# A change to a kernel

A Trainium2 kernel in raw Bass. Each change is traced through the code before it is run; then its result is given, and at the end why.

## The inputs

From the reference program:

~~~python
D_MODEL = 2048
BATCH = 1
SEQ = 256
DEPTH = 2
GRID_W = 64
CTX_LEN = 256
N_EVEN = (DEPTH + 1) // 2
N_ODD = DEPTH // 2
POOL_WINDOWS = (2, 4, 8, 16)
N_POOL = 4
POOL_W = D_MODEL // 2
POOL_GROUP = POOL_W // N_POOL
RWKV_W = D_MODEL // 2
RWKV_HEAD = 64
RWKV_HEADS = RWKV_W // RWKV_HEAD
LORA_W = 64
GN_EPS = 64e-5
ATT_HEADS = 16
HEAD_DIM = D_MODEL // ATT_HEADS
KV_HEADS = 4
GROUP = ATT_HEADS // KV_HEADS
ATT_W = ATT_HEADS * HEAD_DIM
KV_W = KV_HEADS * HEAD_DIM
AXIS_DIM = HEAD_DIM // 2
ROPE_THETA = 10000.0
Q_BLOCK = 128
EV_GATE_W = POOL_W + RWKV_W
EV_IN = POOL_W + 3 * RWKV_W + 4 * LORA_W + EV_GATE_W
EV_SPLITS = (POOL_W, POOL_W + RWKV_W, POOL_W + 2 * RWKV_W, POOL_W + 3 * RWKV_W,
             POOL_W + 3 * RWKV_W + 2 * LORA_W, POOL_W + 3 * RWKV_W + 4 * LORA_W)
OD_IN = ATT_W + 2 * KV_W + ATT_W
DEEPNORM_ALPHA = (2 * DEPTH) ** 0.25
DEEPNORM_BETA = (8 * DEPTH) ** -0.25
DEPTH_2 = 1
N_MEM = 256
D_MIX = D_MODEL
GROUP_W = D_MIX // 4
GLA_HEADS = 4
def setup_inputs(seed=0):
    out = dict(first_inputs(seed))
    for name, value in second_inputs(seed + 1).items():
        if name != "x":
            out[name + "_2"] = value
    return out
def setup_inputs(seed=0):
    import zlib
    import numpy as np
    out = dict(_drawn_inputs(seed))
    spreads = {}
    factors = {'c_ctx': 2.729,
     'mod_b': 8.0,
     'pool_scale': 8.0,
     'rw_mu_lora': 4.712,
     'rw_w2': 8.0,
     'rw_a0': 8.0,
     'rw_k_k': 8.0,
     'rw_k_a': 7.379,
     'rw_gn_g': 8.0,
     'rw_gn_b': 8.0,
     'q_norm_g': 8.0,
     'k_norm_g': 8.0,
     'gla_gk_b_2': 5.535,
     'gla_norm_g_2': 8.0,
     'hy_ffn_b1_2': 8.0,
     'hy_ffn_b2_2': 7.44,
     'hy_sin_freq_2': 8.0,
     'grp_norm_g_2': 4.238,
     'mem_norm_g_2': 8.0,
     'final_norm_g_2': 2.741}
    for name, (base, spread) in spreads.items():
        noise = np.random.default_rng([zlib.crc32(name.encode()), seed]).standard_normal(out[name].shape)
        drawn = base * np.exp(spread * noise) if base else spread * noise
        out[name] = __import__('jax').numpy.asarray(drawn.astype(out[name].dtype))
    for name, factor in factors.items():
        out[name] = (out[name] * factor).astype(out[name].dtype)
    return out
~~~

## The kernel

This version passes the check below. Parts that the changes do not touch are left out, as marked.

~~~python
from contextlib import ExitStack
import numpy as np
import concourse.bass as bass
from concourse import mybir
F32 = mybir.dt.float32
F32R = mybir.dt.float32r
ALU = mybir.AluOpType
ACT = mybir.ActivationFunctionType
AXX = mybir.AxisListType.X
P = 128
D = 2048
KT = D // P
T = 256
# ... lines 14 to 36 left out
W2_K, W2_V, W2_G, W2_LR, W2_F, W2_H, W2_S = 256, 512, 1024, 1536, 1568, 2080, 3616
def _pack(parts):
    at, cols, off = {}, [], 0
    for name, a in parts:
        a = np.asarray(a, np.float64)
        full = np.zeros((P, a.shape[1]))
        full[: a.shape[0]] = a
        at[name] = (off, a.shape[1])
# ... lines 45 to 69 left out
def constants_pool():
    t = np.arange(T)
    rows = []
    for w in POOL_WINDOWS:
        lo, hi = np.clip(t - w // 2, 0, T), np.clip(t - w // 2 + w, 0, T)
        rows.append(np.tile(1.0 / (hi - lo), (P, 1)))
# ... lines 76 to 109 left out
    tt = pos / np.float32(T)
# ... lines 111 to 133 left out
for _n, _, _w in VECS:
# ... lines 135 to 151 left out
MUL, ADD, SUB, POW = ALU.mult, ALU.add, ALU.subtract, ALU.pow
# ... lines 153 to 163 left out
        self.ap, self.at, self.end = ap, base, end
    def take(self, n):
        a, self.at = self.at, self.at + n
        assert self.at <= self.end, (self.at, self.end)
        return self.ap[:, a:a + n]
# ... lines 169 to 173 left out
    def at(self, *name):
        return self.named.get(name) or self.unknown(name)
# ... lines 176 to 179 left out
    def then_inc(self, sem, n):
        return self
class Eng:
    def __init__(self, e, table, sem):
        self.e, self.table, self.sem, self.had, self.tail = e, table, sem, {}, None
    def on(self, sem):
        self.sem = sem
    def n(self, *names, sem=None, by=1):
        s = sem or self.sem
        c = self.table.counts[s] = self.table.counts.get(s, 0) + by
        for name in names:
            self.table.named[name] = (s, c)
        if sem is None:
            self.tail = (s, c)
        return self.table.sems.get(s), by
    def here(self, *name):
        self.table.named[name] = self.tail
    def last(self):
        return self.tail
    def wait_ge(self, sem, count):
        if self.e is not None and self.had.get(sem, 0) < count:
            self.had[sem] = count
            self.e.wait_ge(self.table.sems[sem], count)
    def tt(self, o, a, b, op):
        return Nothing() if self.e is None else self.e.tensor_tensor(o, a, b, op)
# ... lines 205 to 212 left out
    def zero(self, o):
        return Nothing() if self.e is None else self.e.memset(o, 0.0)
# ... lines 215 to 226 left out
    def act(self, o, a, f, scale=1.0, bias=0.0, accum=None):
        if self.e is None:
            return Nothing()
        if accum is not None:
            return self.e.activation(o, a, f, bias=bias, scale=scale, accum_out=accum)
        return self.e.activation(o, a, f, bias=bias, scale=scale)
    def mm(self, o, l, r, start, stop):
        return Nothing() if self.e is None else self.e.matmul(o, l, r, start=start, stop=stop)
    def tr(self, o, a, ident):
        return Nothing() if self.e is None else self.e.transpose(o, a, ident)
# ... lines 237 to 240 left out
        self.slot, self.use, self.base, self.m, self.n, self.after = slot, use, base, m, n, after
        self.name = (slot, use)
class Group:
    def __init__(self, act_, kt, tiles, w, c0, n, kind, args, done, is_feats, order):
        self.act, self.kt, self.tiles, self.w, self.c0, self.n = act_, kt, tiles, w, c0, n
        self.kind, self.args, self.done, self.feats = kind, args, done, is_feats
        self.order = order or list(range(0, kt, 4))
        self.banks = None
    def row(self, k):
        return self.order[k // 4] + k % 4
class Sum:
    def __init__(self, c0, kind, *args):
        self.c0, self.kind, self.args, self.bank = c0, kind, args, None
# ... lines 254 to 276 left out
        self.r, self.v, self.kp, self.t1 = (t(256) for _ in range(4))
        self.AR = t(512).rearrange("p (c a t) -> p c a t", c=2, a=2)
# ... lines 279 to 282 left out
        self.S = [t(64), t(64)]
# ... lines 284 to 292 left out
        self.LR, self.KR = hc(o[:, 0:512]), hc(o[:, 512:1024])
# ... lines 294 to 299 left out
        self.G, self.DI, self.Q = q(2048), q(2304), q(2560)
        self.y, self.yc, self.ysq = q(2816), q(3072), q(3328)
# ... lines 302 to 311 left out
    def cols(self, k, tl=None):
# ... lines 313 to 318 left out
    def cols(self, k, tl=None):
# ... lines 320 to 323 left out
def layout(nc, ctx, I, out):
    M = Memory()
    M.I, M.out = I, out
    def sb(name, n):
        return ctx.enter_context(nc.sbuf_tensor(name, [P, whole(n)], F32))
# ... lines 329 to 332 left out
    M.bank = [ctx.enter_context(nc.psum_tensor(f"bank{i}", [P, 512], F32))[:] for i in range(2)]
    lanes = [ctx.enter_context(nc.psum_tensor(f"lane{i}", [P, 1536], F32))[:] for i in range(2)]
    M.bank += [a[:, 512 * i:512 * i + 512] for a in lanes for i in range(3)]
    M.pair = [a[:, 0:1024].rearrange("p (b n) -> p b n", b=2) for a in lanes]
    M.cm = sb("cm", cm_np.shape[1])[:, 0:cm_np.shape[1]]
    M.vec = sb("vec", NVEC)[:, 0:NVEC]
    M.vx = sb("vx", 16)[:, 0:16]
    M.smod = sb("smod", KT * 32)[:]
    M.smv = M.smod.rearrange("p (k s) -> p k s", s=32)
    M.mrows = sb("mrows", 512)[:]
    M.modv = sb("modv", 192)[:]
    M.omu = sb("omu", 48)[:, 0:48]
    M.gnb = sb("gnb", 8)[:, 0:8]
    M.small = sb("small", 64)[:]
    M.st2 = sb("st2", 64)[:]
    M.ring = sb("ring", RING * PIECE)[:]
# ... lines 349 to 359 left out
    at = lambda o, n: arena[:, o:o + n]
# ... lines 361 to 364 left out
    M.R, M.at = R, at
    def C(name, rows=P):
        a, n = cm_at[name]
        return M.cm[0:rows, a:a + n]
    M.C = C
    M.ident, M.nh = C("ident"), C("neghalf")
    M.SI = [M.cm[:, cm_at[f"sc{d}"][0]:cm_at[f"sc{d}"][0] + 128] for d in range(2)]
    M.vcol = lambda name, i: M.vec[:, VEC_AT[name][0] + i:VEC_AT[name][0] + i + 1]
    M.v0 = lambda n, w: M.vec[:, VEC_AT[n][0]:VEC_AT[n][0] + w]
    M.w0h, M.a0h, M.omka, M.ps_h = M.small[:, 0:16], M.small[:, 16:32], M.small[:, 32:40], M.small[:, 48:56]
    M.mv = [M.modv[:, 96 * l:96 * l + 96].rearrange("p (f s) -> p f s", s=2) for l in range(2)]
    M.mb = [M.vec[:, VEC_AT["mod_b"][0] + 48 * l:VEC_AT["mod_b"][0] + 48 * l + 48] for l in range(2)]
# ... lines 377 to 379 left out
    M.modcol = modcol
    sp = Space(arena, 0, free_words)
    M.h0 = Pair("h0", sp.take(KT * SEQ2), sp.take(KT * SEQ2), KT, R)
    M.hT = M.h0.x
    mark_mix = KT * SEQ2 + 8 * SEQ2
    M.mix_r = at(KT * SEQ2, 8 * SEQ2).rearrange("p (k t) -> p k t", k=8)
    M.lora = [sp.take(256).rearrange("p (j n) -> p j n", j=2) for _ in range(2)]
    lraw = sp.take(2 * 516)
    M.tw, M.ta = sp.take(512), sp.take(512)
    seg2 = lambda ap: ap.rearrange("p (s t) -> p s t", s=2)
    M.wd_p, M.ad_p = seg2(lraw[:, 0:516]), seg2(lraw[:, 516:1032])
    M.rkv = [[seg2(sp.take(516)) for _ in range(3)] for _ in range(2)]
    M.sg = [sp.take(512) for _ in range(2)]
    M.o_d = [lraw[:, 0:512], lraw[:, 512:1024]]
    lanes_at = sp.at
    M.lane = [Lane(sp.take), Lane(sp.take)]
# ... lines 396 to 400 left out
    M.stretch = stretch
    M.stage = [sp.take(512) for _ in range(2)]
    M.spill = nc.dram_tensor("spill", [16, P, 512], F32, kind="Internal").ap()
    M.spill_mix = nc.dram_tensor("spill_mix", [8, P, 512], F32, kind="Internal").ap()
    assert sp.at <= XR, (sp.at, XR)
    M.parts = [(R(at(XR + i * PIECE, PIECE // 2)), R(at(XR + i * PIECE + PIECE // 2, PIECE // 2))) for i in range(3)]
    sp.at = mark_mix
    M.mix_p = sp.take(8 * SEQ2).rearrange("p (k t) -> p k t", k=8)
    M.x_tm = sp.take(4 * D).rearrange("p (t n) -> p t n", t=4)
    mark_pool = sp.at
    M.cpool = sp.take(cp_np.shape[1])
    M.cnt = [M.cpool[:, cp_at[f"cnt{g}"][0]:cp_at[f"cnt{g}"][0] + T].unsqueeze(1).to_broadcast([P, 2, T]) for g in range(4)]
    M.poolw = sp.take(2048).rearrange("p (g k n) -> p g k n", g=4, k=2)
    lo_at = [mark_mix + k * SEQ2 if k < 8 else KT * SEQ2 + (k - 8) * SEQ2 for k in range(KT)]
    M.mix = Tiles("mix", [at(lo_at[k], SEQ2) for k in range(KT)], [at(k * SEQ2, SEQ2) for k in range(KT)], R)
    PADW = 272
    M.edges = sp.take(24 * PADW).rearrange("p (s t) -> p s t", s=24)
    M.apad = [M.edges[:, 2 * i:2 * i + 2, :] for i in range(8)]
    M.sums = [[M.edges[:, 16 + 4 * j + 2 * i:18 + 4 * j + 2 * i, :] for i in range(2)] for j in range(2)]
    M.sgp = at(0, 8 * 512).rearrange("p (f t) -> p f t", f=8)
    assert sp.at + 2048 <= XR
    M.pooled = [[seg2(sp.take(512)) for _ in range(2)] for _ in range(2)]
    sp = Space(arena, mark_pool, XR)
    M.lng, M.lnb = sp.take(D), sp.take(D)
    M.dtmp = sp.take(512)
    lnst = sp.take(128)
    sp.at = XK + 2 * D + 3 * 2048
    M.gbc = [sp.take(D) for _ in range(2)]
    M.lnq = [lnst[:, 32 * tl:32 * tl + 32] for tl in range(4)]
    half_of = lambda side: lambda o: at(o + T * (1 - side), T)
    lat, ctx_ = half_of(LAT), half_of(CTX)
    M.h1l = Tiles("h1l", [lat(o) for o in lo_at], [lat(k * SEQ2) for k in range(KT)], R)
    M.h1c = Tiles("h1c", [ctx_(o) for o in lo_at], [ctx_(k * SEQ2) for k in range(KT)], R)
    M.xk = M.x_tm[:, 2:4, :]
    sp = Space(arena, XK + 2 * D, XR)
    M.ksb = sp.take(4 * 512).rearrange("p (t n) -> p t n", t=4)
    M.vsb = sp.take(4 * 512).rearrange("p (t n) -> p t n", t=4)
    M.kT = sp.take(4 * 512).rearrange("p (h t) -> p h t", h=4)
    qsb_ = sp.take(2 * D)
    M.qsb = qsb_.rearrange("p (t n) -> p t n", t=2)
    M.rtmp = [sp.take(512) for _ in range(3)]
# ... lines 442 to 458 left out
    def X_(name, k=None, rows=P):
        a, n = cx_at[name]
        return cx[0:rows, a:a + n] if k is None else cx[:, a + k * T:a + (k + 1) * T]
# ... lines 462 to 465 left out
    gp = Space(arena, GAP, GAP + 4096)
# ... lines 467 to 475 stand in the diff
    M.gx4 = [M.gx[:, T * i:T * i + T] for i in range(4)]
# ... lines 477 to 548 left out
def order_of_work():
    order = []
    def step(*s):
        order.append(s)
    fillings = [0] * NBANK
    def bank(turn):
        b = turn.next()
        fillings[b] += 1
        return b, fillings[b] - 1
# ... lines 558 to 569 left out
    pair_turns = [[Turn([2]), Turn([3])], [Turn([5]), Turn([6])]]
    unit_turns = [Turn([4]), Turn([7])]
    st_turn, aux = Turn([0, 1, 2, 3, 4]), Turn([5, 6, 7])
# ... lines 573 to 635 left out
    def unit(d, hp, seg):
# ... lines 637 to 663 left out
        yield "solve"
        by, bs = bank(t), pair()
        step("QY", d, n, 0, by)
        step("GH", d, n, bs)
        yield "GH"
        step("QY", d, n, 1, by)
        step("QY", d, n, 2, by)
        yield "QY"
# ... lines 672 to 684 stand in the diff
    mod_todo = [(l, g, k0) for l, g in [(0, g) for g in range(8, 12)] + [(1, g) for g in range(12)] for k0 in range(0, KT, 4)]
    mod_pieces = []
# ... lines 687 to 770 left out
    def rows(act_, kt, tiles, w, c0, n, kind, args=(), done=None, order=None):
        return Group(act_, kt, tiles, w, c0, n, kind, args, done, False, order)
# ... lines 773 to 779 left out
    def stream(groups, turn, first=(0, 0)):
        stretches = [(g, k0, i >= first[0] or k0 >= first[1]) for i, g in enumerate(groups)
                     for k0 in range(0, g.kt, 2 * min(g.kt, PIECE // 2 // g.n))]
        count = 0
        for g, k0, _ in sorted(stretches, key=lambda s: s[2]):
            g.turn = turn
            hk = min(g.kt, PIECE // 2 // g.n)
            m2 = min(2 * hk, g.kt - k0)
            for h in range(0, m2, hk):
                u = Unit(g, k0 + h, min(hk, m2 - h), h, h + hk >= m2)
                u.whole = (k0, m2)
                waiting.append(u)
                count += 1
        def run():
            for _ in range(count):
                prime(min(3, len(waiting)))
                u = waiting.pop(0)
                ahead[0] -= 1
                unit_products(u)
                for _ in range(CHORES[u.group.act == "h1a"]):
                    if chores and next(chores[0], 0) == 0:
                        chores.pop(0)
                yield 1
        return run()
# ... lines 804 to 984 left out
    weave(norm_turned("h1c", [0, 1], aux), fill, 1.15)
    step("h1_done")
    for n in range(4):
        while n not in ready:
            if next(fill, None) is None:
# ... lines 990 to 996 stand in the diff
    step("norm1")
    step("mark", "block2")
    def normed(dst, src, gain, turn, after, summed=False):
        for tl in range(2):
            step("rms", dst, src, tl, after, summed)
            yield
        for ft in range(0, KT, 2):
            step("rms_turned", dst, ft, gain, bank(turn), after)
            yield
    drain(normed("hF0", "xk", 0, turn_all, ("norm1",), summed=True))
# ... lines 1007 to 1009 left out
    drain(to_gla)
# ... lines 1011 to 1204 left out
def sync_program(sp, M, order):
    I = M.I
# ... lines 1207 to 1209 left out
    def load(name, o, a):
        sp.dma(o, a).then_inc(*sp.n((name,), sem=f"ld_{name}", by=16))
# ... lines 1212 to 1214 left out
    def load_piece(pc, w, l, k0, c0):
# ... lines 1216 to 1220 left out
        sp.dma(dst, w_src(src, k0, pc.m, c0, pc.n)).then_inc(*sp.n(("loaded", *pc.name), sem=f"ring_{pc.slot}", by=16))
    def load_xT(q):
        load(f"xT{q}", M.hT[:, 4 * q:4 * q + 4, :], I["k_xT"][:, 4 * q:4 * q + 4, :])
    def load_blocks(pc, k0, m, cols):
        if pc.after:
            sp.wait_ge(*sp.table.at(*pc.after))
        for i, c0 in enumerate(cols):
            dst = M.stretch(pc.base + i * m * P, m * P).rearrange("p (k n) -> p k n", k=m)
            sp.dma(dst, w_src(I["ev_w_in"], k0, m, c0, P)).then_inc(*sp.n(("loaded", *pc.name), sem=f"ring_{pc.slot}", by=16))
    def spill_mix(hp):
        sp.wait_ge(*sp.table.at("mixr", hp))
        sp.dma(M.spill_mix[hp], M.sg[hp % 2]).then_inc(*sp.n(("mix_out", hp), sem=f"mix_out{hp % 2}", by=16))
    def ev_done():
        sp.wait_ge(*sp.table.at("ev_done"))
        for hp in range(HPS - 1):
            sp.wait_ge(*sp.table.at("mix_out", hp))
            load(f"mixb{hp}", M.mix_r[:, hp, :], M.spill_mix[hp])
    def load_lora(hp):
        if hp >= 2:
            for e in ENGINES:
                sp.wait_ge(*sp.table.at("rkv_free", hp - 2, e))
        for j, nm in enumerate(("rw_w2", "rw_a2")):
            sp.dma(M.lora[hp % 2][:, j, :], I[nm][:, hp * P:hp * P + P]) \
                .then_inc(*sp.n(("lora", hp), sem=f"ld_lora{hp % 2}", by=16))
    def load_pool():
        fence("first")
        for f in range(8):
            sp.wait_ge(*sp.table.at("spilled", 2 * f))
# ... lines 1249 to 1251 left out
            if f % 2:
                load(f"poolw{f // 2}", M.poolw[:, f // 2], I["pool_w"][0, f // 2].rearrange("(k p) n -> p k n", p=P))
                for i in (f - 1, f):
                    sp.wait_ge(*sp.table.at("spilled", 2 * i + 1))
# ... lines 1256 to 1264 left out
    def rope_load():
        fence("pool")
        load("crope", M.crope, I["k_rope"])
        load("qg", M.qg, row(I["q_norm_g"][0]))
        load("kg", M.kg, row(I["k_norm_g"][0]))
    def load_ln1():
        fence("att")
        load("ln1g", M.lng1, row(I["ln_g"][1]))
        load("ln1b", M.lnb1, row(I["ln_b"][1]))
    def load_mix():
# ... lines 1275 to 1281 stand in the diff
        load("hw1", M.w1[0:33, :], I["hy_ffn_w1_2"][0])
        load("hw2", M.w2[0:64, :], I["hy_ffn_w2_2"][0])
        for i in range(2):
            load(f"hw3{i}", M.w3s[i][0:64, :], I["hy_ffn_w3_2"][0][:, 1024 * i:1024 * i + 1024])
        load("dec", M.dec, row(I["hy_decay_2"].rearrange("a b c d -> (a b c d)")))
# ... lines 1287 to 1291 left out
    def finish(tl):
        for h in range(2):
            sp.wait_ge(*sp.table.at("result", tl, h))
            c = slice(1536 * h, 1536 + 512 * h)
            sp.dma(M.out[0, tl * P:tl * P + P, c], M.xk[:, tl, c]).then_inc(*sp.n(("stored",), sem="stored", by=16))
        if tl == 1:
            sp.wait_ge(*sp.table.at("stored"))
# ... lines 1299 to 1303 left out
def tensor_program(pe, M, order):
    at, C, ident = pe.table.at, M.C, M.ident
    def fresh(b):
        if b[1]:
            pe.wait_ge(*at("free", b[0], b[1] - 1))
# ... lines 1309 to 1316 left out
    def turn4(b, tiles, *waits):
        fresh(b)
        for w in waits:
            pe.wait_ge(*at(*w))
        for j, a in enumerate(tiles):
            i = pe.tr(M.bank[b[0]][:, j * P:j * P + P], a, ident)
        i.then_inc(*pe.n(("full", *b)))
# ... lines 1324 to 1336 left out
    def mod_col(l, g, b):
        fresh(b)
        pe.wait_ge(*at("cm"))
        pe.wait_ge(*at("mod_row", l, g))
# ... lines 1341 to 1343 left out
    def ev_times(u, j):
# ... lines 1345 to 1350 left out
        pe.wait_ge(*at("h0", k // 4))
# ... lines 1352 to 1379 left out
    def kk_sum(d, n, b):
        pe.wait_ge(*at("kk_sq", d, n))
        head_sums(b, M.lane[d].sq, C("ones_bd")[:, 0:P:64], "kk_sum", d, n)
    def spread(s, b):
        for c in range(2):
            i = pe.tr(M.bank[b[0]][:, c * P:c * P + P], s.rs[:, c * P:c * P + P], ident)
        i.then_inc(*pe.n(("full", *b)))
    def keys(d, n, b):
        pe.wait_ge(*at("kk_rs", d, n))
        spread(M.lane[d], b)
    half = lambda h: slice(64 * h, 64 * h + 64)
# ... lines 1391 to 1397 stand in the diff
        fresh(bp[1])
        pe.wait_ge(*at("A", d, n))
        pe.wait_ge(*at("B", d, n))
        for c, h, q in tiles:
            t = slice(c * P + 64 * q, c * P + 64 * q + 64)
            pe.mm(M.bank[bp[h][0]][half(q), c * 64:c * 64 + 64], s.AR[half(h), c, 0, half(q)], s.B[half(h), t], True, True)
# ... lines 1404 to 1408 left out
    def KR(d, n, h, b):
# ... lines 1410 to 1421 left out
    def double(d, n, i, bp):
# ... lines 1423 to 1446 left out
    def KV(d, n, b):
        s = M.lane[d]
        fresh(b)
        pe.wait_ge(*at("KR", d, n))
# ... lines 1451 to 1455 left out
    def turn_BK(d, n, b):
        s = M.lane[d]
        turn4(b, [s.BDf[:, 0:P], s.BDf[:, P:2 * P], s.KDf[:, 0:P], s.KDf[:, P:2 * P]], ("KD", d, n))
    def solve(d, n, b):
# ... lines 1460 to 1468 left out
    def QY(d, n, k, b):
# ... lines 1470 to 1473 left out
        else:
            pe.wait_ge(*at("QY", d, n, k - 1))
# ... lines 1476 to 1493 left out
        i.then_inc(*pe.n(("full", *b) if k == 2 else ("QY", d, n, k)))
# ... lines 1495 to 1503 left out
    def GH(d, n, bs):
# ... lines 1505 to 1511 left out
    def state(d, n, i, by, bs):
# ... lines 1513 to 1517 left out
        pe.wait_ge(*at("Q", d, n))
# ... lines 1519 to 1525 left out
            m.then_inc(*pe.n(("S_mm", d, n, i)))
# ... lines 1527 to 1543 stand in the diff
    def combine(hp):
        pe.here("rkv_free", hp, "pe")
    def first_done():
        pe.on("pe_rest")
    def times_w(u):
        g = u.group
        hi, lo = (a[:, 0:u.m * g.n].rearrange("p (k n) -> p k n", k=u.m) for a in M.parts[u.part])
        if u.k == 0:
            for b in g.banks:
                fresh(b)
        pe.wait_ge(*at("w", u.number))
        end = u.k + u.m == g.kt
        for j in range(u.m):
            k = u.k + j
            for b, f in zip(g.banks, g.tiles):
                pair, tl = (("h1c", f) if f < 2 else ("h1l", f - 2)) if g.act == "h1a" else (g.act, f)
# ... lines 1560 to 1569 stand in the diff
                    o = M.bank[b[0]][:, 0:g.n]
                pe.mm(o, l_hi, r_hi, k == 0, False)
# ... lines 1572 to 1611 left out
    def scores(n, h, qt, b):
# ... lines 1613 to 1616 left out
    def p_turned(h, kt2, b):
# ... lines 1618 to 1620 left out
    def values(n, h, b):
# ... lines 1622 to 1628 left out
    def attended():
        pe.here("fence", "att", "pe")
    def rms(dst, src, tl, after, summed):
        pe.here("at_rms", dst, tl)
# ... lines 1633 to 1645 stand in the diff
        if i == 0:
            pe.here("gl", i, "pe")
# ... lines 1648 to 1654 stand in the diff
        pe.wait_ge(*at("gl_kd", i))
        for h in range(2):
# ... lines 1657 to 1660 left out
        turn4(b2, [M.kd[:, 0:P], M.kd[:, P:2 * P]])
    def gl_states(d, hp, i, b):
        fresh(b)
        pe.wait_ge(*at("gl_kt", i))
        pe.wait_ge(*at("gla_ready", "act"))
        pe.wait_ge(*at("gla_ready", "dve"))
# ... lines 1667 to 1672 left out
    def gl_out(d, hp, i, h, c, b):
# ... lines 1674 to 1682 left out
    def to_mix(what, gain, j, b):
        src, waits = {"gla": (M.oacc, [("gl_fin", 1)]), "fnet": (M.fo, [("fo", 0), ("fo", 1)]),
                      "hyena": (M.Yr, [("hy_fin", 0), ("hy_fin", 1)])}[what]
        turn4(b, [src[:, tl, (j + i) * P:(j + i + 1) * P] for i in range(2) for tl in range(2)], *waits)
# ... lines 1687 to 1783 left out
        pe.here("ff", "pe")
    def load_fg():
# ... lines 1786 to 1794 stand in the diff
        if s[0] in take:
            take[s[0]](*s[1:])
def vector_program(v, M, order):
    at = v.table.at
# ... lines 1799 to 1806 left out
    def full(b):
        v.wait_ge(*at("full", *b))
    def own():
        v.wait_ge(*v.last())
    def start():
        v.on("dve_even")
        v.zero(M.smod).then_inc(*v.n())
# ... lines 1814 to 1824 left out
    def mod_col(l, g, b):
# ... lines 1826 to 1834 left out
    def h0(q):
# ... lines 1836 to 1840 left out
        for ft in range(4 * q, 4 * q + 4):
            v.wait_ge(*at("h0_hi", ft))
            v.tt(M.h0.lo[ft], M.hT[:, ft, :], M.h0.hi[ft], SUB).then_inc(*v.n(("h0", q)))
    def ev_split(u):
# ... lines 1845 to 1849 left out
    def lora_shift():
# ... lines 1851 to 1862 left out
    def gate_in(hp, b):
# ... lines 1864 to 1866 left out
    def shift(d, n, b):
# ... lines 1868 to 1880 left out
        v.scan(s.bc[:, ::st], M.C("scan"), s.lw[:, ::st]).then_inc(*v.n())
# ... lines 1882 to 1895 left out
    def kk_sum(d, n, b):
        s, hp = M.lane[d], n // 2
        v.wait_ge(*at("ag", d, n))
        v.ts(s.t1, s.ag, M.vcol("k_a", hp), M.omka[:, hp:hp + 1], MUL, ADD).then_inc(*v.n())
        own()
        v.tt(s.kp, s.k, s.t1, MUL).then_inc(*v.n(("kp", d, n)))
    def keys(d, n, b):
# ... lines 1903 to 1907 left out
        v.stt(s.AR[:, :, 0, :], c2(s.kk), -1.0, c2(s.E3[1]), MUL, MUL).then_inc(*v.n(("A", d, n)))
# ... lines 1909 to 1916 left out
    def P_LR(d, n, bp):
# ... lines 1918 to 1922 left out
        v.tt(s.Z[0][:, :, :, 2, :].rearrange("p c h n -> p h c n"), by_hc(M.pair[d][:, :, 0:P]),
             M.C(f"lc{d}").unsqueeze(1).unsqueeze(1).to_broadcast([P, 2, 2, 64]), MUL).then_inc(*v.n(("P", d, n, 0)))
# ... lines 1925 to 1931 stand in the diff
            at_, to = slice(64 * q, 64 * q + 64), slice(64 - 64 * q, 128 - 64 * q)
            v.tt(s.Z[1][to, 1, :, 1, :], s.LR[at_, :, 1, 0, :], M.C("i64")[at_, :].unsqueeze(1).to_broadcast([64, 2, 64]), ADD) \
                .then_inc(*v.n(("TT1_1", d, n)))
    def KR(d, n, h, b):
        s = M.lane[d]
        if h:
# ... lines 1938 to 1943 stand in the diff
        bk = M.bank[bp[0][0]][:, 0:384].rearrange("p (h x n) -> p h x n", h=2, x=3)
        full(bp[0])
        if i < 5:
            x = slice(0, 3, 2) if i < 4 else slice(2, 3)
# ... lines 1948 to 1952 left out
    def QY(d, n, k, b):
        s = M.lane[d]
        if k == 2:
            full(b)
            v.tt(c2(s.Q), c2(M.bank[b[0]][:, 0:256]), s.AR[:, :, 1, :], ADD).then_inc(*v.n(("Q", d, n)))
    def GH(d, n, bp):
# ... lines 1959 to 1963 left out
    def state(d, n, i, by, bs):
        s, seg = M.lane[d], n % 2
        x = 3 - i if d else i
        if i == 0:
            if seg == 0:
                v.zero(s.S[0]).then_inc(*v.n(("S", d, n, 0)))
# ... lines 1970 to 1977 left out
                .then_inc(*v.n(("S", d, n, i + 1), *([("free", *bs[0]), ("free", *bs[1])] if i == 3 - seg else [])))
    def solve(d, n, b):
# ... lines 1980 to 1996 stand in the diff
    def combine(hp):
# ... lines 1998 to 2131 left out
    def copied(b, dst, *names):
        full(b)
        v.cp(dst, M.bank[b[0]][:, 0:dst.shape[-1]]).then_inc(*v.n(("free", *b), *names))
# ... lines 2135 to 2186 left out
    def scores(n, h, qt, b):
# ... lines 2188 to 2201 left out
    def values(n, h, b):
# ... lines 2203 to 2220 left out
    def attended():
# ... lines 2222 to 2229 left out
    def rms(dst, src, tl, after, summed):
# ... lines 2231 to 2258 left out
    def rms_turned(dst, ft, gain, b, after):
# ... lines 2260 to 2264 left out
    def vg_in(b, tl, n):
        if tl % 2:
            copied(b, M.vg[:, tl, 512 * n:512 * n + 512])
    def gla_ready():
        v.here("gla_ready", "dve")
    def gl_gate(d, hp, i, b):
# ... lines 2271 to 2288 left out
    def gl_spread(d, hp, i):
# ... lines 2290 to 2312 left out
    def gl_scores(d, hp, i, b, b2):
# ... lines 2314 to 2317 left out
    def gl_states(d, hp, i, b):
# ... lines 2319 to 2328 left out
    def gl_out(d, hp, i, h, c, b):
# ... lines 2330 to 2338 left out
    def gl_norm(tl):
# ... lines 2340 to 2356 left out
    def us_in(b, f, n):
# ... lines 2358 to 2360 left out
    def uf_in(b, f):
# ... lines 2362 to 2553 left out
    def finish(tl):
# ... lines 2555 to 2557 left out
            v.ts(M.xk[:, tl, 0:1536], M.xk[:, tl, 0:1536], r, None, MUL).then_inc(*v.n(("result", tl, 0)))
# ... lines 2559 to 2565 stand in the diff
        gl_scores, gl_states, gl_out, gl_norm, us_in, uf_in, local_ready, fn_channels, fn_tokens, sc_conv, sc_root, sc_out,
        uh_conv, add_x, x3_done, hy_one, hy_two, hy_taps, hy_sides, hy_filter, hy_rows, hy_there, hy_times, hy_back, hy_norm,
# ... lines 2568 to 2571 left out
def scalar_program(a, M, order):
# ... lines 2573 to 2579 left out
    def full(b):
        a.wait_ge(*at("full", *b))
    def own():
        a.wait_ge(*a.last())
    def copied(b, dst, *names, scale=1.0):
        full(b)
        a.act(dst, M.bank[b[0]][:, 0:dst.shape[-1]], ACT.Copy, scale=scale).then_inc(*a.n(("free", *b), *names))
# ... lines 2587 to 2593 left out
    def mod_row(l, g, b):
        copied(b, M.mrows, ("mod_row", l, g))
    def h0(q):
# ... lines 2597 to 2602 left out
        for ft in range(4 * q, 4 * q + 4):
            own()
            a.wait_ge(*at("h0_lat", ft))
            a.act(M.h0.hi[ft], M.hT[:, ft, :], ACT.Copy).then_inc(*a.n(("h0_hi", ft)))
    def ev_split(u):
# ... lines 2608 to 2615 left out
    def lora_in(j, b):
# ... lines 2617 to 2619 left out
    def lora_shift():
        a.wait_ge(*at("shifted", 0))
        a.act(M.tw, M.tw, ACT.Tanh).then_inc(*a.n(("tw",)))
    def rkv_in(hp, i, b):
# ... lines 2624 to 2629 left out
    def gate_in(hp, b):
# ... lines 2631 to 2634 left out
    def shift(d, n, b):
# ... lines 2636 to 2640 left out
        for i in (1, 0, 2):
            m = (d * 3 + i) * 8 + hp
            a.wait_ge(*at("rkv", hp, i))
            a.act(s.E3[i], M.rkv[hp % 2][i][:, n % 2, 1:257], ACT.Copy, scale=M.omu[:, m:m + 1]).then_inc(*a.n(("kept", d, n, i)))
# ... lines 2645 to 2648 left out
        a.act(s.sq, s.k, ACT.Square, scale=M.vcol("k_k", hp)).then_inc(*a.n(("kk_sq", d, n)))
        a.wait_ge(*tanh)
        a.act(s.lw, s.lw, ACT.Copy, scale=C1, bias=C1).then_inc(*a.n(("lw", d, n)))
        a.act(s.ag, M.bank[b[0]][:, 256:512], ACT.Tanh, scale=0.5, bias=M.a0h[:, w:w + 1]).then_inc(*a.n(("free", *b)))
        own()
        a.act(s.ag, s.ag, ACT.Copy, scale=0.5, bias=0.5).then_inc(*a.n(("ag", d, n)))
    def head_root(d, n, b, name):
        a.wait_ge(*at(name + "_sum", d, n))
        a.act(M.lane[d].dc[:, 8:12], M.bank[b[0]][:, 508:512], ACT.Identity, bias=M.C(name + "_eps")).then_inc(*a.n((name + "_in", d, n)))
    def kk_sum(d, n, b):
# ... lines 2659 to 2672 left out
    def turn_AV(d, n, b):
# ... lines 2674 to 2677 left out
        a.act(s.X[:, :, :, 0:64], chn(M.bank[b[0]][:, 0:256]), ACT.Copy).then_inc(*a.n(("XA", d, n)))
        a.act(s.Vt, chn(M.bank[b[0]][:, 256:512]), ACT.Copy).then_inc(*a.n(("free", *b), ("Vt", d, n)))
    def double(d, n, i, bp):
# ... lines 2681 to 2683 left out
        a.act(s.Z[(i + 1) % 2][:, 1, :, x, :], M.bank[bp[1][0]][:, 0:384].rearrange("p (h x n) -> p h x n", h=2, x=3)[:, :, x, :],
              ACT.Copy).then_inc(*a.n(("free", *bp[1]), ("ZW", d, n, i + 1)))
    def KV(d, n, b):
        s = M.lane[d]
        full(b)
        a.act(s.X[:, :, :, 64:128], M.bank[b[0]][:, 0:256].rearrange("p (c h n) -> p c h n", c=2, h=2), ACT.Copy) \
            .then_inc(*a.n(("free", *b), ("X0", d, n)))
    def turn_BK(d, n, b):
        copied(b, M.lane[d].BKD, ("BKD", d, n))
    def solve(d, n, b):
        copied(b, M.lane[d].Xf, ("X", d, n))
    def state(d, n, i, by, bs):
# ... lines 2696 to 2710 stand in the diff
    def spill_out(i, b):
        st = M.stage[i % 2]
        if i >= 2:
            a.wait_ge(*at("spilled", i - 2))
        copied(b, st)
        own()
        a.dma(M.spill[i], st).then_inc(*a.n(("spilled", i), sem=f"spill{i}", by=16))
# ... lines 2718 to 2723 left out
    def split_w(u):
# ... lines 2725 to 2730 left out
        a.act(hi, src, ACT.Copy).then_inc(*a.n(("w_hi", u.number)))
    def split(name, k, *waits):
# ... lines 2733 to 2735 left out
        a.act(p.hi[k], p.raw[k], ACT.Copy).then_inc(*a.n(("hi", name, k)))
# ... lines 2737 to 2823 left out
    def scores(n, h, qt, b):
# ... lines 2825 to 2828 left out
    def p_turned(h, kt2, b):
# ... lines 2830 to 2841 left out
    def attended():
# ... lines 2843 to 2864 left out
    def rms(dst, src, tl, after, summed):
# ... lines 2866 to 2870 left out
        if not summed:
            own()
            a.act(M.rtm[:, tl, :], x[:, tl, :], ACT.Square, accum=c).then_inc(*a.n(("rms_sq", dst, tl)))
        a.wait_ge(*at("rms_pow", dst, tl))
        own()
        for q in (0, 2):
            c_ = slice(q * 512, q * 512 + 512)
            a.act(M.rtm[:, tl, c_], x[:, tl, c_], ACT.Copy, scale=r).then_inc(*a.n(("rn", dst, tl, q)))
    def rms_turned(dst, ft, gain, b, after):
        p = M.pairs[dst]
        full(b)
        a.wait_ge(*at(*AFTER[after[0]]))
# ... lines 2883 to 2894 stand in the diff
        if tl % 2 == 0:
            copied(b, M.vg[:, tl, 512 * n:512 * n + 512])
    def gla_ready():
        a.here("gla_ready", "act")
    def gl_gate(d, hp, i, b):
# ... lines 2900 to 2909 left out
    def gl_spread(d, hp, i):
# ... lines 2911 to 2914 left out
    def gl_scores(d, hp, i, b, b2):
        full(b2)
        a.wait_ge(*at("gla_zeros"))
        for q in range(2):
            r = slice(64 * q, 64 * q + 64)
            a.act(M.kdz[r, :, :, q, :], M.bank[b2[0]][r, 0:T].rearrange("p (c h n) -> p c h n", c=2, h=2), ACT.Copy) \
                .then_inc(*a.n(("gl_kt", i), *([("free", *b2)] if q else [])))
    def gl_norm(tl):
        a.wait_ge(*at("gl_gain", tl))
        a.act(M.gsq, M.vg[:, tl, 512:1024], ACT.Tanh, scale=0.5).then_inc(*a.n(("gl_tanh", tl)))
    def to_mix(what, gain, j, b):
# ... lines 2926 to 2931 left out
    def us_in(b, f, n):
# ... lines 2933 to 2935 left out
    def uf_in(b, f):
# ... lines 2937 to 3027 left out
    def x_turned(h, b):
# ... lines 3029 to 3031 left out
        a.act(M.pXT, M.bank[b[0]].rearrange("p (k q) -> p k q", k=2), ACT.Copy).then_inc(*a.n(("free", *b), ("pXT", h)))
    def x_values(h, j, b):
        f = 4 * h + j
        full(b)
        a.act(M.oF.hi[f], M.bank[b[0]][:, 0:T], ACT.Copy).then_inc(*a.n(("hi", "oF", f)))
# ... lines 3037 to 3049 left out
    def finish(tl):
        if tl == 1:
            a.wait_ge(*at("x_gain", 2, 1))
            a.wait_ge(*at("fin_pow", tl))
# ... lines 3054 to 3063 stand in the diff
    for s in order:
        if s[0] in take:
            take[s[0]](*s[1:])
def pool_program(g, M, order):
    at = g.table.at
# ... lines 3069 to 3076 left out
    def start():
        g.on("pool_even")
        for p in (M.wd_p, M.ad_p):
            g.zero(p[:, :, 0:1]).then_inc(*g.n())
            g.zero(p[:, :, 257:258]).then_inc(*g.n(("zero_lora",)))
        for par in range(2):
            for p in M.rkv[par]:
                g.zero(p[:, :, 0:1]).then_inc(*g.n())
                g.zero(p[:, :, 257:258]).then_inc(*g.n(("zeros",)))
    def kk_sum(d, n, b):
# ... lines 3087 to 3089 left out
    def keys(d, n, b):
# ... lines 3091 to 3096 left out
        g.tt(s.AR[:, :, 1, :], c2(s.r), c2(s.E3[0]), MUL).then_inc(*g.n(("R", d, n)))
# ... lines 3098 to 3100 left out
    def solve(d, n, b):
        s = M.lane[d]
        g.wait_ge(*at("X", d, n))
# ... lines 3104 to 3113 stand in the diff
    def first_done():
        for e in ENGINES:
# ... lines 3116 to 3119 left out
        g.zero(M.edges[:, :, 0:8]).then_inc(*g.n())
        g.zero(M.edges[:, :, 264:272]).then_inc(*g.n(("pads0",)))
# ... lines 3122 to 3165 left out
    def attended():
# ... lines 3167 to 3169 left out
    def rms(dst, src, tl, after, summed):
        g.wait_ge(*at("rms_in", dst, tl))
        power(M.st2[:, 4 * tl + 1:4 * tl + 2], "rms_pow", dst, tl)
# ... lines 3173 to 3178 stand in the diff
        if i == 0:
            g.here("gl", i, "pool")
    def gl_norm(tl):
        g.wait_ge(*at("gl_in", tl))
        power(M.st2[:, 16:20], "gl_pow", tl)
    def local_ready():
        g.wait_ge(*at("uf2"))
        for u in M.uhp:
            g.zero(u).then_inc(*g.n())
        g.zero(M.chp).then_inc(*g.n(("uh_zeros",)))
# ... lines 3189 to 3193 left out
    def sc_conv(f):
        g.wait_ge(*at("sc_y", f))
        g.tt(M.ysq[:, f, :], M.us[:, f, :], M.us[:, f, :], MUL).then_inc(*g.n(("sc_sq", f)))
# ... lines 3197 to 3222 left out
def program(nc, I, out):
    with ExitStack() as ctx:
        M = layout(nc, ctx, I, out)
        order = order_of_work()
        table = Table()
# ... lines 3228 to 3231 left out
        table.again({s: ctx.enter_context(nc.semaphore(f"s_{s}")) for s in table.counts})
        block = ctx.enter_context(nc.Block())
        @block.sync
        def _(e):
            sync_program(Eng(e, table, "sp"), M, order)
        @block.vector
        def _(e):
            vector_program(Eng(e, table, "dve"), M, order)
        @block.scalar
        def _(e):
            scalar_program(Eng(e, table, "act"), M, order)
        @block.gpsimd
        def _(e):
            pool_program(Eng(e, table, "pool"), M, order)
        @block.tensor
        def _(e):
# ... lines 3248 to 3274 left out
~~~

## The check

Each version is built for the chip and then run in the instruction-level simulator with its race detector on. The run must end, and the outputs must be finite and agree with the reference within bounds. A version can fail by a data race, a semaphore race, a deadlock, NaN or inf, wrong values, a read of memory that it has not written, or a refusal by the build. The simulator fills memory that was never written with NaN and refuses most reads of bytes that still belong to an earlier tile. The race detector takes semaphore waits and drains, with what follows from them, as order. Queue order serves between TensorE's matmuls and transposes, except in the row-tile case below; on another engine it does not order a compute instruction's write after an earlier compute instruction's read, whatever the distance. It also counts as data races, when nothing orders them, two engines on one PSUM bank and 32-partition quadrant, reads included; two matmuls from different row tiles of one tiling mode into one bank and quadrant; and two Pool instructions in which different Q7 cores both read or both write the same 16 partitions, the cores being counted from each operand's start partition. A wait on an engine's compute instruction covers its earlier compute instructions. Most reads of SBUF or PSUM bytes last written under another tensor's name are refused, padding included.

## Change 1, to the kernel above

~~~diff
--- before.py
+++ after.py
@@ -467,9 +467,8 @@
     M.qk = gp.take(4 * T).rearrange("p (f t) -> p f t", f=4)
     M.vg = gp.take(2 * 1024).rearrange("p (t n) -> p t n", t=2)
     M.oacc = gp.take(2 * 512).rearrange("p (t n) -> p t n", t=2)
-    M.lr = [sp.take(T) for _ in range(2)]
+    M.lr = sp.take(T)
     M.gkw = [sp.take(T) for _ in range(2)]
-    M.lrr = sp.take(64).rearrange("p (t n) -> p t n", t=2)
     M.glg = sp.take(P)
     M.gk, M.gab, M.gbc_ = sp.take(T), sp.take(T), sp.take(T)
     M.gx = sp.take(4 * T)
@@ -672,13 +671,12 @@
         for i in range(4):
             step("state", d, n, i, by, bs)
             yield f"state{i}"
-        b = bank(t)
-        step("centre", d, n, by, b)
+        step("bonus", d, n, by)
         yield "centre"
         b2 = bank(pair_turns[d][0])
-        step("gn_sum", d, n, b, b2)
+        step("gn_sum", d, n, by, b2)
         yield "gn_sum"
-        step("read_out", d, n, b, b2)
+        step("read_out", d, n, by, b2)
         yield "read_out"
     made, combined, lora_banks = [0], [-1], {}
     ring_ev, ring_mod = Turn([0, 1]), Turn([2])
@@ -990,7 +988,7 @@
                 finish_chores()
         weave(attend(n), fill)
     step("attended")
-    to_gla = stream([rows("hF0", KT, [0, 1], "w_in_2", W2_LR, 32, "lr_in", (), lambda: step("lr_turned", bank(aux))),
+    to_gla = stream([Group("hF0", KT, [0], "w_in_2", W2_LR, 32, "lr_in", (), None, True, None),
                      feats("hF0", KT, "w_in_2", 0, "qk_in")]
                     + [rows("hF0", KT, [0, 1], "w_in_2", W2_V + 512 * n, 512, "vg_in", (n,)) for n in range(2)], st_turn)
     drain(fill)
@@ -1275,7 +1273,8 @@
         fence("block2")
         load("cx", M.cx, I["k_mix"])
         for d in range(2):
-            load(f"gkw{d}", M.gkw[d][0:16, :], I["gla_gk_w_2"][0, d])
+            sp.wait_ge(*sp.table.at("gkw_zero", d))
+            load(f"gkw{d}", M.gkw[d][16 * d:16 * d + 16, :], I["gla_gk_w_2"][0, d])
         load("glg", M.glg, row(I["gla_norm_g_2"][0]))
     def hy_load():
         fence("hyena")
@@ -1391,7 +1390,14 @@
     tiles = [(c, x, y) for c in range(2) for x in range(2) for y in range(2)]
     def turn_AV(d, n, b):
         s = M.lane[d]
-        turn4(b, [s.AR[:, 0, 0, :], s.AR[:, 1, 0, :], s.v[:, 0:P], s.v[:, P:2 * P]], ("v", d, n), ("A", d, n))
+        fresh(b)
+        pe.wait_ge(*at("v", d, n))
+        for c in range(2):
+            pe.mm(M.bank[b[0]][:, T + c * P:T + c * P + P], s.v[:, c * P:c * P + P], C("cen_bd"), True, True)
+        pe.wait_ge(*at("A", d, n))
+        for c in range(2):
+            i = pe.tr(M.bank[b[0]][:, c * P:c * P + P], s.AR[:, c, 0, :], ident)
+        i.then_inc(*pe.n(("full", *b)))
     def P_LR(d, n, bp):
         s = M.lane[d]
         fresh(bp[0])
@@ -1527,17 +1533,15 @@
         for h in range(2):
             m = pe.mm(M.bank[by[0]][half(h), 256 + x * 64:256 + x * 64 + 64], Sc[half(h), :], s.Q[half(h), t], False, i == 3)
         m.then_inc(*pe.n(("y_mm", d, n, i)))
-    def centre(d, n, by, b):
+    def bonus(d, n, by):
         s = M.lane[d]
-        fresh(b)
-        pe.wait_ge(*at("y", d, n))
-        pe.mm(M.bank[b[0]][:, 0:256], C("cen_bd"), s.y, True, True)
+        pe.wait_ge(*at("Q", d, n))
         pe.wait_ge(*at("rk", d, n))
-        pe.mm(M.bank[b[0]][:, 256:512], C("ones_bd"), s.t1, True, True).then_inc(*pe.n(("full", *b)))
-    def gn_sum(d, n, b, b2):
+        pe.mm(M.bank[by[0]][:, 0:256], C("ones_bd"), s.t1, True, True).then_inc(*pe.n(("bonus_sum", d, n)))
+    def gn_sum(d, n, by, b2):
         pe.wait_ge(*at("gn_sq", d, n))
         head_sums(b2, M.lane[d].ysq, C("head_mean"), "gn_sum", d, n)
-    def read_out(d, n, b, b2):
+    def read_out(d, n, by, b2):
         pe.wait_ge(*at("gn_rs", d, n))
         spread(M.lane[d], b2)
         pe.here("unit_end", d, n, "pe")
@@ -1560,10 +1564,10 @@
                 kk = g.row(k)
                 pe.wait_ge(*at(pair, kk))
                 if g.feats:
-                    c = slice(f * P, f * P + P)
+                    c = slice(f * P, min(f * P + P, g.n))
                     r_hi, r_lo = M.pairs[pair].cols(kk)
                     l_hi, l_lo = hi[:, j, c], lo[:, j, c]
-                    o = M.bank[b[0]][:, 0:T]
+                    o = M.bank[b[0]][0:c.stop - c.start, 0:T]
                 else:
                     l_hi, l_lo = M.pairs[pair].cols(kk, tl)
                     r_hi, r_lo = hi[:, j, :], lo[:, j, :]
@@ -1633,13 +1637,6 @@
     def rms_turned(dst, ft, gain, b, after):
         turn4(b, [M.rtm[:, tl, (ft + j) * P:(ft + j + 1) * P] for j in range(2) for tl in range(2)],
               ("rn", dst, 0, ft // 4), ("rn", dst, 1, ft // 4))
-    def lr_turned(b):
-        fresh(b)
-        pe.wait_ge(*at("lrr", 1))
-        for d in range(2):
-            for tl in range(2):
-                i = pe.tr(M.bank[b[0]][0:16, (2 * d + tl) * P:(2 * d + tl + 1) * P], M.lrr[:, tl, 16 * d:16 * d + 16], ident)
-        i.then_inc(*pe.n(("full", *b)))
     def gla_ready():
         pe.here("rtm_read")
     def gl_gate(d, hp, i, b):
@@ -1648,7 +1645,7 @@
         fresh(b)
         pe.wait_ge(*at(f"gkw{d}"))
         pe.wait_ge(*at("lr"))
-        pe.mm(M.bank[b[0]][:, 0:T], M.gkw[d][0:16, hp * P:hp * P + P], M.lr[d][0:16, :], True, True) \
+        pe.mm(M.bank[b[0]][:, 0:T], M.gkw[d][0:32, hp * P:hp * P + P], M.lr[0:32, :], True, True) \
             .then_inc(*pe.n(("full", *b)))
     def gl_scores(d, hp, i, b, b2):
         fresh(b)
@@ -1786,9 +1783,9 @@
         pe.here("gate_up_read")
     take = {f.__name__: f for f in (
         start, mod, mod_col, ev_times, lora, kk_sum, keys, turn_AV, P_LR, KR, double, KV,
-        turn_BK, solve, QY, GH, state, centre, gn_sum, read_out,
+        turn_BK, solve, QY, GH, state, bonus, gn_sum, read_out,
         combine, first_done, times_w, pool_mix, pool_done, gate_row, lat_done, ctx_done, h1, h1_done, v_rows, k_turned, q_turned,
-        scores, p_turned, values, attended, rms, rms_turned, lr_turned, gla_ready, gl_gate, gl_scores, gl_states, gl_out,
+        scores, p_turned, values, attended, rms, rms_turned, gla_ready, gl_gate, gl_scores, gl_states, gl_out,
         to_mix, fn_channels, fn_tokens, sc_sum, sc_out, x3_done, hy_one, hy_two, hy_taps, hy_filter, hy_rows, hy_there,
         hy_back, kv_done, x_scores, x_turned, x_values, ff_go, load_fg, fence, mark)}
     for s in order:
@@ -1925,7 +1922,8 @@
         v.tt(s.LR.rearrange("p h c a n -> p h c (a n)"), by_hc(M.pair[d][:, :, P:3 * P]),
              M.SI[d].unsqueeze(1).unsqueeze(1).to_broadcast([P, 2, 2, P]), MUL) \
             .then_inc(*v.n(("free", *bp[0]), ("free", *bp[1]), ("LR", d, n, 0)))
-        own()
+    def plus_one(s, d, n):
+        v.wait_ge(*at("LR", d, n, 0))
         v.tt(s.Z[1][:, 0, :, 1, :], s.LR[:, :, 0, 0, :], M.C("i64").unsqueeze(1).to_broadcast([P, 2, 64]), ADD) \
             .then_inc(*v.n(("TT1", d, n)))
         for q in range(2):
@@ -1938,6 +1936,7 @@
             full(b)
             v.tt(s.KR.rearrange("p h c a n -> p (h c) (a n)"), c4(M.bank[b[0]]),
                  M.SI[d].unsqueeze(1).to_broadcast([P, 4, P]), MUL).then_inc(*v.n(("free", *b), ("KR", d, n)))
+            plus_one(s, d, n)
     def double(d, n, i, bp):
         s = M.lane[d]
         cur, new = s.Z[i % 2], s.Z[(i + 1) % 2]
@@ -1980,17 +1979,17 @@
         s, hp = M.lane[d], n // 2
         v.wait_ge(*at("kp", d, n))
         v.stt(s.t1, s.r, M.vcol("r_k", hp), s.kp, MUL, MUL).then_inc(*v.n(("rk", d, n)))
-    def centre(d, n, by, b):
+    def bonus(d, n, by):
         s = M.lane[d]
-        full(b)
-        v.wait_ge(*at("gn_sq", d, n))
-        v.tt(s.t1, M.bank[b[0]][:, 256:512], s.v, MUL).then_inc(*v.n(("bonus", d, n)))
-    def read_out(d, n, b, b2):
+        v.wait_ge(*at("bonus_sum", d, n))
+        v.tt(s.t1, M.bank[by[0]][:, 0:256], s.v, MUL).then_inc(*v.n(("bonus", d, n)))
+    def read_out(d, n, by, b2):
         s, (hp, seg) = M.lane[d], divmod(n, 2)
         full(b2)
         v.cp(s.yc, M.bank[b2[0]][:, 0:256]).then_inc(*v.n(("free", *b2)))
         own()
-        v.tt(s.yc, s.yc, M.bank[b[0]][:, 0:256], MUL).then_inc(*v.n(("free", *b)))
+        v.wait_ge(*at("gn_sq", d, n))
+        v.tt(s.yc, s.yc, M.bank[by[0]][:, 256:512], MUL).then_inc(*v.n(("free", *by)))
         own()
         v.stt(M.o_d[d][:, seg * T:seg * T + T], s.yc, M.vcol("gn_g", d * 8 + hp), s.t1, MUL, ADD).then_inc(*v.n(("o", d, n)))
         v.here("unit_end", d, n, "dve")
@@ -2559,7 +2558,7 @@
         c_ = slice(1536, 2048)
         v.stt(M.xk[:, tl, c_], M.xk[:, tl, c_], r, M.fg[:, c_], MUL, MUL).then_inc(*v.n(("result", tl, 1)))
     take = {f.__name__: f for f in (
-        start, mod_col, h0, ev_split, lora_shift, gate_in, shift, kk_sum, keys, P_LR, KR, double, solve, QY, GH, state, centre,
+        start, mod_col, h0, ev_split, lora_shift, gate_in, shift, kk_sum, keys, P_LR, KR, double, solve, QY, GH, state, bonus,
         read_out, combine, first_done, split_w, split, pool, pool_mix, pool_done, gate_diag, add_first, ctx_done,
         norm0, norm0_q, h1, h1_done, to_q, to_k, to_v, k_rows, v_rows, q_rows, hn_square, hn_gain, hn_turn, hn_turned, hn_done, scores, soften,
         values, gate_heads, add_second, attended, norm1, rms, rms_turned, vg_in, gla_ready, gl_gate, gl_decay, gl_spread, gl_keys,
@@ -2696,15 +2695,11 @@
         s = M.lane[d]
         if i == 3:
             a.wait_ge(*at("y_mm", d, n, 3))
-            a.act(s.y, M.bank[by[0]][:, 256:512], ACT.Copy).then_inc(*a.n(("free", *by), ("y", d, n)))
-    def centre(d, n, by, b):
-        s = M.lane[d]
-        full(b)
-        a.act(s.ysq, M.bank[b[0]][:, 0:256], ACT.Square).then_inc(*a.n(("gn_sq", d, n)))
-    def gn_sum(d, n, b, b2):
+            a.act(s.ysq, M.bank[by[0]][:, 256:512], ACT.Square).then_inc(*a.n(("gn_sq", d, n)))
+    def gn_sum(d, n, by, b2):
         head_root(d, n, b2, "gn")
         widen(d, n, "gn")
-    def read_out(d, n, b, b2):
+    def read_out(d, n, by, b2):
         a.here("unit_end", d, n, "act")
     def combine(hp):
         a.here("rkv_free", hp, "act")
@@ -2883,12 +2878,9 @@
         for j in range(2):
             a.act(p.hi[ft + j], M.bank[b[0]][:, j * T:j * T + T], ACT.Copy, scale=M.gain(gain, ft + j)) \
                 .then_inc(*a.n(("hi", dst, ft + j)))
-    def lr_in(b, tl):
-        copied(b, M.lrr[:, tl, :], ("lrr", tl))
-    def lr_turned(b):
-        full(b)
-        for d in range(2):
-            a.act(M.lr[d][0:16, :], M.bank[b[0]][0:16, d * T:d * T + T], ACT.Copy).then_inc(*a.n(("free", *b), ("lr",)))
+    def lr_in(b, f):
+        full(b)
+        a.act(M.lr[0:32, :], M.bank[b[0]][0:32, 0:T], ACT.Copy).then_inc(*a.n(("free", *b), ("lr",)))
     def qk_in(b, f):
         copied(b, M.qk[:, f, :], scale=0.125 if f < 2 else 1.0)
     def vg_in(b, tl, n):
@@ -3054,10 +3046,10 @@
             a.act(M.xk[:, tl, 0:1536], M.xk[:, tl, 0:1536], ACT.Copy, scale=M.st2[:, 41 + 2 * tl:42 + 2 * tl]) \
                 .then_inc(*a.n(("result", tl, 0)))
     take = {f.__name__: f for f in (
-        start, mod_row, h0, ev_split, lora_in, lora_shift, rkv_in, gate_in, shift, kk_sum, gn_sum, state, turn_AV, double, KV, turn_BK, solve, centre, read_out,
+        start, mod_row, h0, ev_split, lora_in, lora_shift, rkv_in, gate_in, shift, kk_sum, gn_sum, state, turn_AV, double, KV, turn_BK, solve, read_out,
         combine, spill_out, first_done, split_w, pool, pool_done, gate_row, norm0_q, h1, h1_done, to_q, to_k, to_v,
         k_rows, v_rows, q_rows, hn_square, hn_scale, k_turned, q_turned, scores, p_turned, gate_heads, attended, norm1, rms,
-        rms_turned, lr_in, lr_turned, qk_in, vg_in, gla_ready, gl_gate, gl_spread, gl_scores, gl_norm, to_mix, us_in, uf_in,
+        rms_turned, lr_in, qk_in, vg_in, gla_ready, gl_gate, gl_spread, gl_scores, gl_norm, to_mix, us_in, uf_in,
         fn_channels, fn_tokens, uh_in, load_fg, add_x, hy_one, hy_two, hy_taps, hy_sides, hy_filter, hy_rows, hy_there, hy_norm,
         mem_done, kf_in, vr_in, kv_done, xq_in, xq_done, x_scores, x_turned, x_values, ff_go, ff_gate, ff_up, finish, fence, mark)}
     take["split"] = split_step
@@ -3104,10 +3096,10 @@
         g.wait_ge(*at("dc", d, n))
         g.tt(c4(s.DI), M.C("i64").unsqueeze(1).to_broadcast([P, 4, 64]),
              s.dc[:, 0:4].unsqueeze(2).to_broadcast([P, 4, 64]), MUL).then_inc(*g.n(("DI", d, n)))
-    def gn_sum(d, n, b, b2):
+    def gn_sum(d, n, by, b2):
         g.wait_ge(*at("gn_in", d, n))
         power(M.lane[d].dc[:, 8:12], "gn_pow", d, n)
-    def read_out(d, n, b, b2):
+    def read_out(d, n, by, b2):
         g.here("unit_end", d, n, "pool")
     def combine(hp):
         g.here("rkv_free", hp, "pool")
@@ -3173,6 +3165,8 @@
     def load_mix():
         for e in ENGINES:
             g.wait_ge(*at("fence", "block2", e))
+        for d in range(2):
+            g.zero(M.gkw[d][0:32, :]).then_inc(*g.n(("gkw_zero", d)))
         for z in (M.zq_, M.kz_, M.kdz_):
             g.zero(z).then_inc(*g.n(("gla_zeros",)))
     def gl_gate(d, hp, i, b):
~~~

### Trace

1. Hunks in order.
- Layout: `M.lr` becomes one [P, T] region; `M.lrr` is removed.
- Order: `centre` and its own `b = bank(t)`, the next filling of the same bank, give way to `bonus` on bank `by`; `gn_sum` and `read_out` take `by`.
- The `W2_LR` group becomes a feats group, tiles [0], n=32, no `lr_turned`.
- SP: the `gkw{d}` load waits on `gkw_zero` and lands in partitions 16d..16d+16.
- PE `turn_AV`: v goes through two matmuls with `cen_bd` into columns 256:512; A is transposed into 0:256.
- PE `bonus`: `ones_bd` times `s.t1` into `by` columns 0:256, increments `bonus_sum`.
- PE `times_w`: the feats slice is clipped to `g.n`, output rows 0:width.
- PE `lr_turned` removed; `gl_gate` contracts over rows 0:32.
- DVE: the TT1 adds move from `P_LR` into `plus_one`, called in `KR` at h=1.
- DVE `bonus` reads `by` 0:256; `read_out` reads `by` 256:512 after `gn_sq` and frees `by`.
- ACT `state` at i=3 squares `by` 256:512 into `s.ysq`, increments `gn_sq`; `centre` removed.
- ACT `lr_in` copies bank rows 0:32 to `M.lr`.
- Pool: signature changes; zeroing of `M.gkw[d][0:32]`.
- The `take` tables follow the renames.

2. Bank `by`, the accesses after the change. `by = bank(t)` is one [P, 512] fp32 bank, 2 KiB per partition. For unit (d, n):
- PE `QY` k=0..2, ending in `("full", *b)`; DVE `QY` reads columns 0:256 and increments `("Q", d, n)`.
- PE `state` i=0..3 writes columns `256 + x*64`, both halves h, so partitions 0..127; the last increments `("y_mm", d, n, 3)`.
- ACT `state`: `a.wait_ge(*at("y_mm", d, n, 3))`, then reads `M.bank[by[0]][:, 256:512]`, all four quadrants, increments `gn_sq`.
- PE `bonus`: writes `M.bank[by[0]][:, 0:256]`; `ones_bd` has 128 columns (`kk_sum` slices it `0:P:64`), so all four quadrants.
- DVE `bonus`: waits `bonus_sum`, reads 0:256.
- DVE `read_out`: waits `gn_sq`, reads 256:512, frees.

3. Is the PE `bonus` write ordered with the ACT square? The step order is `state` 3, then `bonus`. On PE, `bonus` follows the matmul that increments `y_mm` 3. Its waits are `at("Q", d, n)` and `at("rk", d, n)`. `Q` comes from DVE `QY`, before any `state`. `rk` comes from DVE `solve`, earlier still. Both are DVE increments that precede `y_mm` 3, while the ACT square begins only after `y_mm` 3. Neither can carry the square's completion. The first PE wait on `gn_sq` is in `gn_sum`, the step after `bonus`. In the other direction, ACT's square waits only on `y_mm` 3, which the `bonus` matmul comes after, so that wait does not cover it.

4. Concrete trip. Lane 0 uses `Turn([4])`, so `by` is bank 4; lane 1 uses bank 7. First unit, d=0, n=0: PE issues the i=3 matmuls into bank 4, columns 448:512 (x=3), increments `y_mm`. ACT reads bank 4 columns 256:512. PE passes `Q` and `rk`, both already met, and writes bank 4 columns 0:256. For d=1, x=0 at i=3, bank 7, the same sequence. A middle unit and the last unit repeat it unchanged, since none of these waits depends on n.

5. Could the interleaving with the other lane supply the order? A `yield "state3"` lies between the two steps, so PE may execute steps of the other lane in between, and the weave is in lines left out. A wait on a later ACT instruction would cover the square. That would need a step, placed between this lane's `state` 3 and `bonus` in every unit, whose PE part waits, directly or through another engine, on an ACT increment issued after the square. With steps alternating, one step of the other lane falls between; its PE waits concern that lane's earlier steps, whose ACT instructions stand before the square in ACT's queue. The printed lines give no order.

6. Do disjoint columns excuse it? The Trainium skill's page "PSUM — Partial Sum Buffer" states that two engines on one bank and quadrant collide even at different addresses, and advises guarding by bank and quadrant. The check counts it likewise. In the passing code ACT's read of `by` ended with `("free", *by)`, and `centre` took `fresh(b)` and waited on `("y", d, n)` before its matmul; both waits went with the removed block. Finding: PE write and ACT read on bank `by` with nothing between them, a data race in every unit.

7. DVE `bonus` against the ACT square. The old DVE `centre` had `v.wait_ge(*at("gn_sq", d, n))` before its PSUM read. The new `bonus` waits only on `bonus_sum`, which by step 3 does not imply `gn_sq`. DVE then reads bank `by` 0:256 while ACT may read 256:512, a second conflict on the same bank, reads included. The `gn_sq` wait reappears only in `read_out`.

8. Freeing `by`. DVE `read_out` frees after waiting on `gn_sq` and after its own `bonus` read, and a wait on that instruction covers the earlier DVE ones. The next `fresh` on bank 4 or 7 is therefore closed.

9. Accumulation bits. `bonus` has start True and clears the bits of the whole bank, but the y group has closed at i=3, PE matmuls complete in order, and data in 256:512 stays. `Q` orders the overwrite of 0:256 after DVE's read. `s.t1` is rewritten by DVE after `bonus_sum`, which covers PE's read of it.

10. `turn_AV`. `lhsT = s.v[:, cP:cP+P]`, `rhs = cen_bd` yields v transposed with each head's mean removed, in the columns where the transposes of v stood. `("full", *b)` sits on the last transpose and covers the matmuls. y is linear in v, so it arrives centred if the state starts at zero, as `v.zero(s.S[0])` does.

11. `plus_one`. It waits on `("LR", d, n, 0)`, replacing `own()`. `TT1` is produced in `KR` h=1; a cycle would need PE to wait on `TT1` before filling that bank. PE's `KR` and `double` bodies are left out.

12. The lr path. `Group` with tiles [0] takes one bank; c = slice(0, 32); output rows 0:32, columns 0:256. For the other feats groups `min` leaves 128. `lr_in` writes rows 0:32, and `gl_gate` reads rows 0:32 after `lr`. Pool zeroes `gkw[d][0:32]` after the block2 fence, SP waits on `gkw_zero` d, then loads 16 rows. For d=1 rows 16:32 of gkw meet rows 16:32 of lr, the second direction's features; zero rows cancel the rest. PE's wait on `gkw{d}` covers the zeroing through the DMA. Pool's later zeros go to other regions. Space shrinks by 320 words.

13. Weighing. Steps 10 to 12 show no build refusal or wrong value in the printed lines. The conflict of step 6 stands in the first RWKV unit, long before the lr path, and depends on no timing, since the detector looks for waits; step 7 follows it directly. The forecast is a data race on bank `by` between PE `bonus` and ACT's square.

Verdict before the run: it fails with a data race (chance of passing: 9 in 100).

### Result

The version failed with a data race.

~~~text
PsumBankConflict: PSUM bank conflict (core 0): PE WRITE(lane0) and the earlier Activation READ(lane0) both use PSUM bank 4, partitions 0-31, and nothing orders them: the earlier instruction is Activation instruction #118 and engine PE is only synchronized with Activation instructions through #117.
Prior Instruction I-8543 : ACT Activation wait:S[s_pe_even]>=113 out=[dt.float32@arena_set+29360:[[43584, 128], [1, 256]]] in=[dt.float32@lane0_set+1280:[[1536, 128], [1, 256]], 0, 1, 0] func=ActivationFunctionType.Square  update:S[s_act_even]++1
Current Instruction I-15129 :  PE Matmult out=[dt.float32@lane0_set+1024:[[1536, 128], [1, 256]]] in=[dt.float32@arena_set+23840:[[43584, 128], [1, 256]], dt.float32@cm_set+128:[[1504, 128], [1, 128]]] start_tensor_calc=True stop_tensor_calc=True tile_size=(128, 128) tile_position=(0, 0)  update:S[s_pe_even]++1
~~~

## Trying a fix

Steps 3 and 6 found this: PE's `bonus` matmul writes bank 4 while Activation instruction #118, the `ysq` Square, is uncovered, PE being synchronized only through #117. `bonus` needs a `gn_sq` wait, which also orders DVE's later read, step 7's conflict, through `bonus_sum`.

~~~diff
--- before.py
+++ after.py
@@ -1537,4 +1537,5 @@
         s = M.lane[d]
         pe.wait_ge(*at("Q", d, n))
+        pe.wait_ge(*at("gn_sq", d, n))
         pe.wait_ge(*at("rk", d, n))
         pe.mm(M.bank[by[0]][:, 0:256], C("ones_bd"), s.t1, True, True).then_inc(*pe.n(("bonus_sum", d, n)))
~~~

The Square increments `gn_sq` on completion and itself waits only on `y_mm` 3, which PE issues before `bonus`, so the new wait orders the write after the read and closes no cycle. DVE's `bonus` inherits the order through `bonus_sum`, in both lanes. What remains is a fault that the first one hid: the moved `plus_one`, the 32-column `W2_LR` product or the layout shortened by 320 words, each partly resting on left-out lines. Chance of passing: 77 in 100.

The patched version passed the check.

The pass confirms that ordering PE's `bonus` after ACT's square removes the reported race; the patched version was not run on a chip. The patch cures the fault and keeps the change. The `Q` wait in `bonus` was redundant on PE before the patch too, since PE's `state` waits on `Q` of the same unit earlier. Issuing `bonus` after `gn_sum`, where PE already waits on `gn_sq`, is another place to mend, untested.

## Why change 1 failed

The check and the Trainium skill's page "PSUM — Partial Sum Buffer" give the rule: two engines on one bank and quadrant collide even at disjoint columns. Before the change, PE's next matmul in `centre` came after `fresh(b)` and the wait on `("y", d, n)`. On a chip the run goes wrong when the two overlap: the page reports an error status and wrong data for colliding readers.

The trace in hindsight. Steps 3, 4 and 6 decided it, and the message confirms the bank and both column ranges. Step 5 could not see the left-out weave; the message settles that no covering wait exists for this unit. Step 4's "First unit, d=0, n=0" is confirmed only as far as bank 4, which is lane 0's; the message names no unit. The second conflict, of step 7, was not reported; in the patched version `bonus_sum` follows PE's wait on `gn_sq`, so the DVE read is ordered too. Step 11 rested on left-out `KR` and `double` bodies. The patched version keeps the code of steps 10 to 12, which clears it in the simulator only.

To carry over. When a change drops a filling of a PSUM bank and reuses spare columns of a live one, list every engine's access to that bank and find an order by waits, direct or through another engine, between each pair on different engines that share a quadrant, since disjoint columns there still collide. Check also which waits leave with the removed step.
